# A change to a kernel

A Trainium2 kernel in Tile. Each change is traced through the code before it is run; then its result is given, and at the end why.

## The inputs

From the reference program:

~~~python
D_MODEL = 1024
BATCH = 1
SEQ = 512
DEPTH = 1
DEC_BATCH = 1
DEC_SEQ = 1024
PAST_LEN = 128
HEAD_DIM = 128
A_Q_HEADS = 8
A_KV_HEADS = 2
A_HALF_WINDOW = 128
A_BLOCK = 128
B_GROUPS = ((128, 1), (512, 4), (2048, 16))
B_HEADS = 4
B_BLOCK = 64
D_FF = 4 * D_MODEL
ROPE_THETA = 10000.0
EPS = 1e-6
NEG = -1e30
A_Q = A_Q_HEADS * HEAD_DIM
A_KV = A_KV_HEADS * HEAD_DIM
B_W = B_HEADS * HEAD_DIM
N_B = len(B_GROUPS)
D_IN = A_Q + 2 * A_KV + 3 * N_B * B_W + 2 * D_MODEL
kernel_name = "hybrid_window_dilated_encoder"
_drawn_inputs = setup_inputs
def setup_inputs(seed: int = 0) -> dict:
    key = jax.random.key(seed)
    ks = jax.random.split(key, 14)
    f32 = jnp.float32
    def nrm(k, shape, scale):
        return jax.random.normal(k, shape, f32) * scale
    return {
        "x_prompt": nrm(ks[0], (BATCH, SEQ, D_MODEL), 1.0),
        "x_sample": nrm(ks[1], (DEC_BATCH, DEC_SEQ, D_MODEL), 1.0),
        "w_in": nrm(ks[2], (DEPTH, D_MODEL, D_IN), D_MODEL ** -0.5),
        "sink": nrm(ks[3], (DEPTH, A_Q_HEADS), 0.5),
        "w_a": nrm(ks[4], (DEPTH, A_Q, D_MODEL), A_Q ** -0.5),
        "w_b": nrm(ks[5], (DEPTH, B_W, D_MODEL), B_W ** -0.5),
        "w_o": nrm(ks[6], (DEPTH, D_MODEL, D_MODEL), D_MODEL ** -0.5),
        "g_pre_mix": 1.0 + nrm(ks[7], (DEPTH, D_MODEL), 0.1),
        "g_post_mix": 1.0 + nrm(ks[8], (DEPTH, D_MODEL), 0.1),
        "g_pre_mlp": 1.0 + nrm(ks[9], (DEPTH, D_MODEL), 0.1),
        "g_post_mlp": 1.0 + nrm(ks[10], (DEPTH, D_MODEL), 0.1),
        "w_1": nrm(ks[11], (DEPTH, D_MODEL, D_FF), D_MODEL ** -0.5),
        "w_2": nrm(ks[12], (DEPTH, D_FF, D_MODEL), D_FF ** -0.5),
    }
def setup_inputs(seed=0):
    import zlib
    import numpy as np
    out = dict(_drawn_inputs(seed))
    spreads = {}
    factors = {'sink': 8.0}
    for name, (base, spread) in spreads.items():
        noise = np.random.default_rng([zlib.crc32(name.encode()), seed]).standard_normal(out[name].shape)
        drawn = base * np.exp(spread * noise) if base else spread * noise
        out[name] = __import__('jax').numpy.asarray(drawn.astype(out[name].dtype))
    for name, factor in factors.items():
        out[name] = (out[name] * factor).astype(out[name].dtype)
    return out
~~~

## The kernel

This version passes the check below. Parts that the changes do not touch are left out, as marked.

~~~python
from contextlib import ExitStack
import numpy as np
import concourse.bass as bass
import concourse.tile as tile
from concourse import mybir
from concourse._compat import with_exitstack
F32 = mybir.dt.float32
F32R = mybir.dt.float32r
BF16 = mybir.dt.bfloat16
AF = mybir.ActivationFunctionType
ALU = mybir.AluOpType
PSUM = bass.MemoryType.PSUM
DRAM = bass.MemoryType.DRAM
D = 1024
HD = 128
P = 128
KT = D // P
DFF = 4096
# ... lines 19 to 22 left out
SEQS = (512, 1024)
BIG = 3.0e38
T = sum(SEQS)
OFF = (0, SEQS[0])
NT = T // 512
NR = T // P
def _table():
    half, L = HD // 2, max(SEQS)
    inv = np.power(np.float64(10000.0), -np.arange(half, dtype=np.float64) / half).astype(np.float32)
    ang = (np.arange(L, dtype=np.float32)[None, :] * inv[:, None]).astype(np.float32).astype(np.float64)
# ... lines 33 to 42 left out
    out += [band(p, p, 64), same(4)]
    return np.concatenate(out, 1).astype(np.float32)
M_A, M_1, M_2L, M_3L, M_2S, M_3S, M_END = np.cumsum([0, 384, 256, 384, 128, 128, 128]).tolist()
@with_exitstack
def encoder_kernel(ctx: ExitStack, tc: tile.TileContext, A: dict, outs: dict):
    nc = tc.nc
    w_in, w_a, w_b, w_o, w_1, w_2 = (A[k][0] for k in ("w_in", "w_a", "w_b", "w_o", "w_1", "w_2"))
    xs = [A[k][0].rearrange("(r p) d -> r p d", p=P) for k in ("x_prompt", "x_sample")]
    ys = [outs[k][0].rearrange("(r p) d -> r p d", p=P) for k in ("y_prompt", "y_sample")]
# ... lines 52 to 63 stand in the diff
    nc.sync.dma_start(ident, A["ident"])
    mhalf = fixed.tile([P, 1], F32, name="mhalf")
    nc.vector.memset(mhalf, -0.5)
    nsink = fixed.tile([P, AQ], F32, name="nsink")
    ones = fixed.tile([1, P], F32, name="ones")
    nc.vector.memset(ones, 1.0)
    def bcast(pool, src, n, name, **kw):
        t = pool.tile([P, n], F32, name=name, **kw)
        nc.sync.dma_start(t, bass.AP(tensor=src.tensor, offset=src.offset, ap=[[0, P], [1, n]]))
        return t
    def load_w(src, kt, cols):
        raw = wp.tile([P, kt, cols], F32, tag="raw", name="raw", bufs=2)
        wh = wp.tile([P, kt, cols], F32R, tag="wH", name="wH")
        wl = wp.tile([P, kt, cols], F32R, tag="wL", name="wL")
        nc.sync.dma_start(raw, src.rearrange("(k p) f -> p k f", p=P))
        nc.scalar.activation(wh, raw, AF.Copy)
        nc.gpsimd.tensor_sub(wl, raw, wh.bitcast(F32))
        return wh, wl
    def split(h, l, src):
        nc.scalar.activation(h, src, AF.Copy)
        nc.vector.tensor_sub(l, src, h.bitcast(F32))
    def mm3(out, sh, sl, mh, ml, first, last):
        nc.tensor.matmul(out, sh, mh, start=first, stop=False)
        nc.tensor.matmul(out, sh, ml, start=False, stop=False)
        nc.tensor.matmul(out, sl, mh, start=False, stop=last)
    def mm_tile():
        return ps.tile([P, 512], F32, tag="mm", name="mm")
    def rstd(st):
        nc.vector.tensor_scalar(st[:, 0:1], st[:, 0:1], 1.0 / D, EPS, op0=ALU.mult, op1=ALU.add)
        nc.gpsimd.tensor_tensor(st[:, 2:3], st[:, 0:1], mhalf, op=ALU.pow)
        return st[:, 2:3]
    def rms(pool, src, junk):
        st = pool.tile([P, 3], F32, tag="rs", name="rs", bufs=4)
        nc.scalar.activation(junk, src, AF.Square, accum_out=st[:, 0:1])
        return rstd(st)
    def to_T(pools, xn, hH, hL, cols):
        pts = [p.tile([P, 4, P], F32, tag=tag, name="pt", bufs=4 if tag == "py" else None) for p, tag in pools]
        for b, pt in enumerate(pts):
            for k in range(4):
                nc.tensor.transpose(pt[:, k, :], xn[:, (4 * b + k) * P:(4 * b + k + 1) * P], ident)
        for b, pt in enumerate(pts):
            split(hH[:, 4 * b:4 * b + 4, cols], hL[:, 4 * b:4 * b + 4, cols], pt)
    hpool = tc.alloc_tile_pool(name="hT", bufs=1, reuse_waits="tile")
    hH = hpool.tile([P, KT, T], F32R, name="hH")
    hL = hpool.tile([P, KT, T], F32R, name="hL")
    psb = tc.alloc_tile_pool(name="psb", bufs=2, space=PSUM, reuse_waits="tile")
    aw = tc.alloc_tile_pool(name="aw", bufs=2, side="right", reuse_waits="tile")
    ST = [aw.tile([P, BH, 2, 3, L // P], F32, name=f"ST{i}", bufs=1) for i, L in enumerate(SEQS)]
    ST1 = [aw.tile([P, BH, 2, L // P], F32, name=f"ST1{i}", bufs=1) for i, L in enumerate(SEQS)]
    tab = aw.tile([P, 2, max(SEQS)], F32, name="tab", bufs=1)
    mask = aw.tile([P, M_END], F32, name="mask", bufs=1)
    def qk_tile(which, si, dt):
        return aw.tile([P, 2, SEQS[si]], dt, tag=f"{which}{si}", name=f"{which}{si}", bufs=1)
    held = {}
    def qk_held(which, si, dt):
        if (which, si, dt) not in held:
            held[which, si, dt] = qk_tile(which, si, dt)
        return held[which, si, dt]
    loads, units, last_use, due = [], [], [], []
    def add_load(src, kt, cols):
        loads.append((src, kt, cols))
        last_use.append(None)
        return len(loads) - 1
    def add_unit(ls, fn):
        for n in ls:
            last_use[n] = len(units)
        units.append(fn)
    raws, ws = {}, {}
    def start_load(n):
        src, kt, cols = loads[n]
        raws[n] = wp.tile([P, kt, cols], F32, tag="raw", name="raw", bufs=2)
        nc.sync.dma_start(raws[n], src.rearrange("(k p) f -> p k f", p=P))
    def end_load(n):
        src, kt, cols = loads[n]
        raw = raws.pop(n)
        wh = wp.tile([P, kt, cols], F32R, tag="wH", name="wH")
        wl = wp.tile([P, kt, cols], F32R, tag="wL", name="wL")
        for kk in (slice(0, 2), slice(2, 4)) if n < 2 else (slice(0, kt),):
            nc.scalar.activation(wh[:, kk], raw[:, kk], AF.Copy)
            (nc.vector if n == 1 and kk.start else nc.gpsimd).tensor_sub(wl[:, kk], raw[:, kk], wh[:, kk].bitcast(F32))
        ws[n] = wh, wl
    later = []
    def z_units(n, t, done):
        tk = slice(t * 512, (t + 1) * 512)
        st = {}
        def unit(k):
            if k == 0:
                st["p"] = mm_tile()
            wh, wl = ws[n]
# ... lines 153 to 157 left out
    def rope_units(n, t, which, plane, folded, out):
        si = int(t * 512 >= OFF[1])
        L = SEQS[si]
        R, b = L // P, (t * 512 - OFF[si]) // 512
        tk = slice(b * 512, (b + 1) * 512)
        def done(p):
            whole = qk_held(which, si, F32R if plane is None else F32)
            o = out[si] = whole if plane is None else whole[:, plane]
            zs = aw.tile([P, 512], F32, tag="zs", name="zs")
            zc = aw.tile([P, 512], F32, tag="zc", name="zc", bufs=1)
            ov, cv, sv = zc if plane is None else o[:, tk], zc, zs
            if folded:
                ov = o.rearrange("k (r p) -> k p r", p=P)[:, b * 512 // R:(b + 1) * 512 // R]
                cv, sv = (v.rearrange("k (p r) -> k p r", r=R) for v in (zc, zs))
            later.append(lambda: nc.vector.tensor_mul(zc, p, tab[:, 0, tk]))
            later.append(lambda: nc.vector.tensor_mul(zs[0:64], p[64:128], tab[64:128, 1, tk]))
            later.append(lambda: nc.vector.tensor_mul(zs[64:128], p[0:64], tab[0:64, 1, tk]))
            later.append(lambda: nc.vector.tensor_add(ov, cv, sv))
            if plane is None:
                later.append(lambda: nc.scalar.activation(o[:, 0, tk], zc, AF.Copy))
                later.append(lambda: nc.vector.tensor_sub(o[:, 1, tk], zc, o[:, 0, tk].bitcast(F32)))
        z_units(n, t, done)
    def gate_units(F):
        n = add_load(w_in[:, GB + F * P:GB + (F + 1) * P], KT, P)
        for t in range(NT):
            def done(p, t=t):
                gt = aw.tile([P, 512], F32, tag="zs", name="gt")
                evac(gt, p)
                nc.sync.dma_start(g_dr[F * P:(F + 1) * P, t * 512:(t + 1) * 512], gt)
# ... lines 187 to 196 left out
    def v_units(ls, kind, out, part=None):
        size = lambda s: len(range(s.start, s.stop, s.step or 1))
        todo = [[(si, j, pk)] for si in range(2) for j, pk in enumerate(picks(kind, si))]
# ... lines 200 to 207 left out
        while i < len(joined):
            grp = [joined[i]]
            one = lambda g: len(g) == 1 and size(g[0][2]) == P
# ... lines 211 to 215 left out
    def v_pair(ls, grp, out):
        st = {}
        def unit(jj, q):
# ... lines 219 to 223 left out
            for k in (2 * q, 2 * q + 1):
                wh, wl = ws[ls[k // 4]]
                mm3(st["p"][:m, jj, :], hH[:, k, pk], hL[:, k, pk], wh[:, k % 4, :], wl[:, k % 4, :],
                    k == 0, k == KT - 1)
            if jj == len(grp) - 1 and q == 3:
# ... lines 229 to 232 left out
                if len(grp) == 2:
                    si, j, _ = grp[0][0]
                    nc.scalar.copy(out[si][:, j:j + 2, :], p)
                else:
                    lo = 0
# ... lines 238 to 245 left out
    def evac(out, src):
        ev[0] += 1
        if ev[0] % 2:
            nc.scalar.copy(out, src)
        else:
            nc.vector.tensor_copy(out, src)
    def q_of(t, i):
        return t[:, i * P:(i + 1) * P]
    class Block:
        def __init__(self, hd, si, i):
            self.hd, self.si, self.i = hd, si, i
        def scores(self):
            kind, kT, qT, v, vc, head = (self.hd[x] for x in ("kind", "kT", "qT", "v", "vc", "head"))
            si, i = self.si, self.i
            L = SEQS[si]
# ... lines 261 to 268 left out
                st = aw.tile([P, 3], F32, tag="st", name="st", bufs=4)
# ... lines 270 to 309 left out
        def turn(self):
            sizes = self.sizes
            pt = psb.tile([P, len(sizes), P], F32, tag="pt", name="pt")
            self.pT = pT = aw.tile([P, len(sizes), P], F32, tag="pT", name="pT")
            a = 0
            for b, z in enumerate(sizes):
                nc.tensor.transpose(pt[:z, b, :], self.s[:, a:a + z], ident)
                a += z
            b = 0
            while b < len(sizes):
                e = b + 1
                while e < len(sizes) and sizes[e] == sizes[b]:
                    e += 1
                evac(pT[:sizes[b], b:e], pt[:sizes[b], b:e])
                b = e
# ... lines 325 to 344 left out
        for si, L in enumerate(SEQS):
            n = L // P
            tp = psb.tile([8 * n, P], F32, tag="pt", name="tp")
# ... lines 348 to 368 left out
    GB = AQ * HD + 2 * AKV * HD + 9 * 512
# ... lines 370 to 377 left out
        heads.append(dict(kind=kind, kT=kT, qT={}, v=v, vc=vc, head=head, row=o_row))
# ... lines 379 to 471 left out
    xt, xh = {}, (slice(0, 512), slice(512, D))
    def start_row(r):
        xt[r] = qk_held("kq"[r // 2 % 2], 1, F32)[:, r % 2]
        for cc in xh if r == 0 else (slice(0, D),):
            nc.sync.dma_start(xt[r][:, cc], row(xs, r)[:, cc])
    def norm_row(r):
        x = xt[r]
        junk = aw.tile([P, D], BF16, tag="zs", name="junk")
        if r:
            rs = rms(aw, x, junk)
        else:
            st = aw.tile([P, 3], F32, tag="rs", name="rs", bufs=4)
# ... lines 484 to 488 left out
            rs = rstd(st)
        for cc in (slice(0, D),) if r else xh:
# ... lines 491 to 501 left out
    for cc in xh:
# ... lines 503 to 532 left out
    slot = 0
# ... lines 534 to 557 left out
    pe.__exit__(None, None, None)
    aw.release()
    def gate(F, pool, tag, bufs):
        wh, wl = load_w(w_in[:, GB + F * P:GB + (F + 1) * P], KT, P)
        for t in range(NT):
            gt = pool.tile([P, 512], F32, tag=tag, name="gt", bufs=bufs)
            p = mm_tile()
            tk = slice(t * 512, (t + 1) * 512)
            for k in range(KT):
                mm3(p, wh[:, k], wl[:, k], hH[:, k, tk], hL[:, k, tk], k == 0, k == KT - 1)
            evac(gt, p)
            nc.sync.dma_start(g_dr[F * P:(F + 1) * P, t * 512:(t + 1) * 512], gt)
            yield
    mg = tc.alloc_tile_pool(name="mg", bufs=1, reuse_waits="tile")
    def merge(h, t):
        tk = slice(t * 512, (t + 1) * 512)
        si = int(t * 512 >= OFF[1])
        og = mg.tile([P, 3, 512], F32, tag="og", name="og")
        nc.sync.dma_start(og, o_dr.rearrange("(g p) f -> g p f", p=P)[AQ + h::BH, :, tk].rearrange("g p f -> p g f"))
        fb = mg.tile([P, 3, 512], F32, tag="fb", name="fb")
        src = f_dr[si][h, :, t * 512 - OFF[si]:(t + 1) * 512 - OFF[si]]
        nc.sync.dma_start(fb, bass.AP(tensor=src.tensor, offset=src.offset, ap=[[0, P]] + list(src.ap)))
# ... lines 580 to 582 left out
        nc.sync.dma_start(o_dr[(AQ + h) * P:(AQ + h + 1) * P, tk], og[:, 0])
    units = [(h, t) for t in range(NT) for h in range(BH)]
    for F in range(7, 16):
        for i, _ in enumerate(gate(F, mg, "gt", 2)):
            if units and (F + i) % 2:
                merge(*units.pop(0))
    mg.release()
    m1 = tc.alloc_tile_pool(name="m1", bufs=2, side="right", reuse_waits="tile")
    def load_o(j, t):
        oh = m1.tile([P, 512], F32R, tag="oH", name="oH", bufs=6)
        ol = m1.tile([P, 512], F32R, tag="oL", name="oL", bufs=6)
        raw = m1.tile([P, 512], F32, tag="ro", name="ro", bufs=3)
        nc.sync.dma_start(raw, o_dr[j * P:(j + 1) * P, t * 512:(t + 1) * 512])
        split(oh, ol, raw)
# ... lines 597 to 599 left out
    def sig(sg, b, F, t):
        nc.sync.dma_start(sg, g_dr[(b * KT + F) * P:(b * KT + F + 1) * P, t * 512:(t + 1) * 512])
        nc.scalar.activation(sg, sg, AF.Sigmoid)
        return sg
    hpool.release()
    psb.release()
    act = tc.alloc_tile_pool(name="act", bufs=3, reuse_waits="tile")
    pb = tc.alloc_tile_pool(name="pb", bufs=5, space=PSUM, reuse_waits="tile")
    def act_tile(dt=F32R):
        return (act.tile([P, KT, 512], dt, tag="aH", name="aH"), act.tile([P, KT, 512], dt, tag="aL", name="aL"))
    mT = []
    for t in range(NT):
        mH, mL = act_tile()
        mT.append((mH, mL))
        sa = [sg_tile(0) for _ in range(KT)]
        for br, (j0, j1), w in ((0, (0, AQ), w_a), (1, (AQ, AQ + BH), w_b)):
            acc = [mm_tile() if F < 3 else pb.tile([P, 512], F32, tag="m5", name="m5") for F in range(KT)]
            for j in range(j0, j1):
                wh, wl = load_w(w[(j - j0) * P:(j - j0 + 1) * P, :], 1, D)
                oh, ol = load_o(j, t)
                for F in range(KT):
                    fc = slice(F * P, (F + 1) * P)
                    mm3(acc[F], wh[:, 0, fc], wl[:, 0, fc], oh, ol, j == j0, j == j1 - 1)
            for F in range(KT):
                if br == 0:
                    sg = sig(sa[F], 0, F, t)
                    with tc.high_priority(400):
                        nc.vector.tensor_mul(sg, acc[F], sg)
                else:
                    sg = sig(sg_tile(1), 1, F, t)
                    with tc.high_priority(400):
                        nc.vector.tensor_mul(sg, acc[F], sg)
                    nc.vector.tensor_add(sa[F], sg, sa[F])
# ... lines 633 to 648 stand in the diff
            src, kt, cols = srcs[i]
            wraw[i] = wp.tile([P, kt, cols], F32, tag="raw", name="raw", bufs=2)
            nc.sync.dma_start(wraw[i], src.rearrange("(k p) f -> p k f", p=P))
    def w_split(i):
        if i < len(srcs):
            src, kt, cols = srcs[i]
            raw = wraw.pop(i)
            wh = wp.tile([P, kt, cols], F32R, tag="wH", name="wH")
            wl = wp.tile([P, kt, cols], F32R, tag="wL", name="wL")
            nc.scalar.activation(wh, raw, AF.Copy)
            nc.gpsimd.tensor_sub(wl, raw, wh.bitcast(F32))
            wsp[i] = wh, wl
    class Rows:
        def __init__(self, t):
            self.t = t
            self.sq = [yp.tile([P, 3], F32, tag="sq", name="sq", bufs=8) for _ in range(4)]
            self.yt = [yp.tile([P, D], F32, tag="yt", name="yt", bufs=4) for _ in range(4)]
            self.x, self.rs = {}, {}
        def squares(self, r, c, p, out=None):
            nc.scalar.activation(p if out is None else out, p, AF.Square, accum_out=self.sq[r][:, c:c + 1])
# ... lines 669 to 676 stand in the diff
                nc.gpsimd.tensor_add(st[:, 0:1], st[:, 0:1], st[:, 1:2])
            nc.gpsimd.tensor_scalar(st[:, 0:1], st[:, 0:1], 1.0 / D, EPS, op0=ALU.mult, op1=ALU.add)
            nc.gpsimd.tensor_tensor(st[:, 2:3], st[:, 0:1], mhalf, op=ALU.pow)
# ... lines 680 to 694 stand in the diff
            nc.scalar.activation(self.yt[r], self.x[r], AF.Square, accum_out=st[:, 0:1])
            return st
        def pre_factor(self, r, st):
            self.rs[r] = self.factor(st, False)
# ... lines 699 to 708 stand in the diff
    def py_tile(tag):
        if tag == "mm":
            return mm_tile()
        return pm.tile([P, 512], F32, tag=tag, name="py", bufs=4 if tag == "py" else 1)
    last = None
    mid = tc.manual_schedule()
    mid.__enter__()
    for i in range(3):
        w_start(i)
    w_split(0)
    w_split(1)
# ... lines 720 to 727 stand in the diff
        if last:
            for r in {0: (0, 1), 1: (2,), 2: (3,)}.get(spot, ()):
                last.first(r)
        w_split(i + 2)
        if last and spot < 4:
            last.second(spot)
        wh, wl = wsp.pop(i)
        mH, mL = mT[t]
        for r in (1, 2, 3, 0) if c and end else range(4):
            if kk == 0:
                py[c, r] = py_tile("py" if not c or (end and not r) else "mm" if r else "pt")
            rr = slice(r * P, (r + 1) * P)
            for k in range(2):
                K = 2 * kk + k
                mm3(py[c, r], mH[:, K, rr], mL[:, K, rr], wh[:, k], wl[:, k], K == 0, K == KT - 1)
        if last and 2 <= spot <= 5:
            last.turn(spot - 2, *(("mm", "mm") if spot < 4 else ("pt", "py") if end else ("py", "py")))
        for r in {3: (0, 1), 4: (2,), 5: (3,)}.get(spot, ()):
            cur.evac(r, 0, py[0, r])
        if spot == 7 and not end:
            for r in range(4):
                cur.load_x(r)
                cur.evac(r, 1, py[1, r])
# ... lines 751 to 918 stand in the diff
def kernel(**inputs):
    import concourse.bacc as _bacc
    from concourse.bass_utils import run_bass_kernel_spmd as _run
    nc = _bacc.Bacc("TRN2", target_bir_lowering=False, num_devices=1)
    given = {name: np.ascontiguousarray(inputs[name]) for name in _INS}
    given["ident"] = np.eye(P, dtype=np.float32)
    given["tab"] = _table()
    given["mask"] = _mask()
    arrays, args = {}, {}
    for name, a in given.items():
        arrays[f"in_{name}"] = a
        args[name] = nc.dram_tensor(f"in_{name}", a.shape, mybir.dt.from_np(a.dtype), kind="ExternalInput").ap()
    outs = {name: nc.dram_tensor(f"out_{name}", shape, F32, kind="ExternalOutput").ap() for name, shape in _OUTS}
# ... lines 932 to 934 left out
    return tuple(r.results[0][f"out_{name}"] for name, _ in _OUTS)
~~~

## The check

Each version is built for the chip and then run in the instruction-level simulator with its race detector on. The run must end, and the outputs must be finite and agree with the reference within bounds. A version can fail by a data race, a semaphore race, a deadlock, NaN or inf, wrong values, a read of memory that it has not written, or a refusal by the build. The simulator fills memory that was never written with NaN and refuses most reads of bytes that still belong to an earlier tile. Tile gives a tile its slot at its first write; tiles of one tag take their slots in the order in which the code first writes them, while other ready work may be reordered; a deadlock over slots is found when the kernel is built. The race detector takes semaphore waits and drains, with what follows from them, as order. Queue order serves between TensorE's matmuls and transposes, except in the row-tile case below; on another engine it does not order a compute instruction's write after an earlier compute instruction's read, whatever the distance. It also counts as data races, when nothing orders them, two engines on one PSUM bank and 32-partition quadrant, reads included; two matmuls from different row tiles of one tiling mode into one bank and quadrant; and two Pool instructions in which different Q7 cores both read or both write the same 16 partitions, the cores being counted from each operand's start partition. A wait on an engine's compute instruction covers its earlier compute instructions. Most reads of SBUF or PSUM bytes last written under another tensor's name are refused, padding included.

## Change 1, to the kernel above

~~~diff
--- before.py
+++ after.py
@@ -52,12 +52,14 @@
     R0 = SEQS[0] // P
     row = lambda v, r: v[0][r] if r < R0 else v[1][r - R0]
     fixed = ctx.enter_context(tc.tile_pool(name="fixed", bufs=1))
-    wp = ctx.enter_context(tc.tile_pool(name="wp", bufs=3))
+    wp = tc.alloc_tile_pool(name="wp", bufs=3)
     dram = ctx.enter_context(tc.tile_pool(name="dram", bufs=1, space=DRAM))
     ps = ctx.enter_context(tc.tile_pool(name="ps", bufs=3, space=PSUM))
     o_dr = dram.tile([(AQ + 3 * BH) * P, T], F32, name="o_dr")
     g_dr = dram.tile([2 * D, T], F32, name="g_dr")
     x2_dr = dram.tile([NR, P, D], F32, name="x2_dr")
+    h2_dr = dram.tile([NT, P, KT, 512], F32, name="h2_dr")
+    u_dr = dram.tile([DFF, T], F32, name="u_dr")
     f_dr = [dram.tile([BH, 3, L], F32, name=f"f_dr{i}") for i, L in enumerate(SEQS)]
     s_dr = [dram.tile([BH, 2, L], F32, name=f"s_dr{i}") for i, L in enumerate(SEQS)]
     ident = fixed.tile([P, P], F32, name="ident")
@@ -633,16 +635,12 @@
                     split(mH[:, F, :], mL[:, F, :], sa[F])
     pb.release()
     m1.release()
-    b4 = tc.alloc_tile_pool(name="b4", bufs=1, reuse_waits="tile")
     yp = tc.alloc_tile_pool(name="yp", bufs=1, side="right", reuse_waits="tile")
-    xp = tc.alloc_tile_pool(name="xp", bufs=2, reuse_waits="tile")
     pm = tc.alloc_tile_pool(name="pm", bufs=1, space=PSUM, reuse_waits="tile")
     gpm = bcast(yp, A["g_post_mix"], D, "gpm")
     g2 = bcast(yp, A["g_pre_mlp"], D, "g2")
-    h2 = [tuple(b4.tile([P, KT, 512], F32R, tag=k, name=k) for k in ("bH", "bL"))]
     steps = [(t, c, kk) for t in range(NT) for c in range(2) for kk in range(4)]
     srcs = [(w_o[kk * 256:(kk + 1) * 256, c * 512:(c + 1) * 512], 2, 512) for _, c, kk in steps]
-    srcs += [(w_1[:, 0:P], KT, P), (w_2[0:P, :], 1, D), (w_1[:, P:2 * P], KT, P)]
     wraw, wsp = {}, {}
     def w_start(i):
         if i < len(srcs):
@@ -669,8 +667,8 @@
         def evac(self, r, c, p):
             nc.scalar.copy(self.yt[r][:, c * 512:(c + 1) * 512], p)
             self.squares(r, c, p)
-        def load_x(self, r, at=None):
-            self.x[r] = (yp if r < 2 else xp).tile([P, D], F32, tag="xt", name="xt", bufs=2) if at is None else at
+        def load_x(self, r):
+            self.x[r] = yp.tile([P, D], F32, tag="xt", name="xt", bufs=4)
             nc.sync.dma_start(self.x[r], row(xs, 4 * self.t + r))
         def factor(self, st, both):
             if both:
@@ -680,15 +678,11 @@
             return st[:, 2:3]
         def post_factor(self, r):
             self.rs[r] = self.factor(self.sq[r], True)
-        def post(self, r, p=None):
+        def post(self, r):
             y = self.yt[r]
-            if p is None:
-                nc.vector.scalar_tensor_tensor(y, y, self.rs[r], gpm, op0=ALU.mult, op1=ALU.mult)
-            else:
-                for cc, src in ((slice(0, 512), y[:, 0:512]), (slice(512, D), p)):
-                    nc.vector.scalar_tensor_tensor(y[:, cc], src, self.rs[r], gpm[:, cc], op0=ALU.mult, op1=ALU.mult)
-        def add(self, r, eng):
-            eng.tensor_add(self.x[r], self.x[r], self.yt[r])
+            nc.vector.scalar_tensor_tensor(y, y, self.rs[r], gpm, op0=ALU.mult, op1=ALU.mult)
+        def add(self, r):
+            nc.vector.tensor_add(self.x[r], self.x[r], self.yt[r])
             nc.sync.dma_start(x2_dr[4 * self.t + r], self.x[r])
         def pre_squares(self, r):
             self.st = st = yp.tile([P, 3], F32, tag="rs", name="rs", bufs=4)
@@ -699,10 +693,16 @@
         def pre(self, r):
             nc.vector.scalar_tensor_tensor(self.yt[r], self.x.pop(r), self.rs[r], g2, op0=ALU.mult, op1=ALU.mult)
         def turn(self, r, *banks):
-            to_T([(ps if tag == "mm" else pm, tag) for tag in banks], self.yt[r], *h2[self.t], slice(r * P, (r + 1) * P))
+            hst = yp.tile([P, KT, P], F32, tag="hst", name="hst", bufs=2)
+            for b, tag in enumerate(banks):
+                pt = (ps if tag == "mm" else pm).tile([P, 4, P], F32, tag=tag, name="pt", bufs=4 if tag == "py" else None)
+                for k in range(4):
+                    nc.tensor.transpose(pt[:, k, :], self.yt[r][:, (4 * b + k) * P:(4 * b + k + 1) * P], ident)
+                evac(hst[:, 4 * b:4 * b + 4], pt)
+            nc.sync.dma_start(h2_dr[self.t][:, :, r * P:(r + 1) * P], hst)
         def first(self, r):
             self.post(r)
-            self.add(r, nc.vector)
+            self.add(r)
         def second(self, r):
             self.pre_factor(r, self.pre_squares(r))
             self.pre(r)
@@ -720,8 +720,6 @@
     for i, (t, c, kk) in enumerate(steps):
         end = t == NT - 1
         if (c, kk) == (0, 0):
-            if t:
-                h2.append(act_tile())
             cur, py = Rows(t), {}
         spot = 4 * c + kk
         w_start(i + 3)
@@ -751,168 +749,383 @@
                 cur.post_factor(r)
         if spot == 7:
             last = cur
-    xp.release()
-    ups = [tc.alloc_tile_pool(name="up", bufs=3, reuse_waits="tile")]
+    act.release()
+    wp.release()
     NC = DFF // P
-    un_ = [0]
-    def u_tile(w1, t, eng=nc.gpsimd, at=None, bank="mm"):
-        p = py_tile(bank)
-        for k in range(KT):
-            mm3(p, w1[0][:, k], w1[1][:, k], h2[t][0][:, k], h2[t][1][:, k], k == 0, k == KT - 1)
-        if at is None:
-            up = ups[un_[0] % 5 // 3]
-            un_[0] += 1
-            uh = up.tile([P, 512], F32R, tag="uH", name="uH")
-            ul = up.tile([P, 512], F32R, tag="uL", name="uL")
-        else:
-            uh, ul = at
-        v = ups[0].tile([P, 512], F32, tag="u", name="u", bufs=1)
-        nc.scalar.activation(v, p, AF.Relu)
-        if eng is nc.scalar:
-            eng.activation(v, v, AF.Square)
-        else:
-            eng.tensor_mul(v, v, v)
-        split(uh, ul, v)
-        return uh, ul
-    def mlp_row(r, us, w2s, early=False, first=False):
-        rr = slice(r % 4 * P, (r % 4 + 1) * P)
-        for half in range(2):
-            cc = slice(half * 512, (half + 1) * 512)
-            if not early:
-                p = pf.tile([P, 512], F32, tag="p2", name="p2")
+    HF = NC // 2
+    ws = tc.alloc_tile_pool(name="ws", bufs=1, reuse_waits="tile")
+    ma = tc.alloc_tile_pool(name="ma", bufs=1, reuse_waits="tile")
+    class Split:
+        def __init__(self):
+            self.at = {}
+        def get(self, name, k):
+            return self.at[name](k)
+    def hi_lo(pool, tag, shape, bufs):
+        return (pool.tile(shape, F32R, tag=f"{tag}H", name=f"{tag}H", bufs=bufs),
+                pool.tile(shape, F32R, tag=f"{tag}L", name=f"{tag}L", bufs=bufs))
+    def cut(dst, src, eng):
+        h, l = dst
+        nc.scalar.activation(h, src, AF.Copy)
+        eng.tensor_sub(l, src, h.bitcast(F32))
+    V, G = nc.vector, nc.gpsimd
+    def left(x, y, kt, ss, s4, out, tiles, eng, at):
+        a, b = slice(0, kt), slice(kt, 2 * kt)
+        def sums():
+            eng["S3"].tensor_sub(ss()[:, b], x()[:, a], y()[:, a])
+            eng["S1"].tensor_add(y()[:, a], y()[:, a], y()[:, b])
+            eng["S2"].tensor_sub(ss()[:, a], y()[:, a], x()[:, a])
+            eng["S4"].tensor_sub(s4(), x()[:, b], ss()[:, a])
+        def one(names, tag, src):
+            def go():
+                t = tiles(tag)
+                cut(t, src(), eng[names[0]])
+                for i, n in enumerate(names):
+                    out.at[n] = lambda k, i=i: (t[0][:, i * kt + k], t[1][:, i * kt + k])
+            return go
+        return [(at[0], sums), (at[1], one(("P1", "P2"), "wc", x)), (at[2], one(("P6", "P7"), "wc", ss)),
+                (at[3], one(("P5", "P4"), "wc", y)), (at[4], one(("P3",), "w4", s4))]
+    banks = {}
+    clock = [0]
+    class Quad:
+        def __init__(self, kt, width, done, lhs, rhs):
+            self.kt, self.width, self.done, self.lhs, self.rhs = kt, width, done, lhs, rhs
+        def bank(self):
+            name = min(banks, key=lambda n: banks[n][0])
+            pool, tag = banks[name][1:]
+            banks[name] = (1 << 30, pool, tag)
+            return name, pool.tile([P, 512], F32, tag=tag, name=tag, bufs=1)[:, :self.width]
+        def free(self, name):
+            clock[0] += 1
+            banks[name] = (clock[0],) + banks[name][1:]
+        def mul(self, p, name, first, last):
+            rhs = self.rhs()
+            for k in range(self.kt):
+                sh, sl = self.lhs.get(name, k)
+                mh, ml = rhs.get(name, k)
+                s, e = first and k == 0, last and k == self.kt - 1
+                nc.tensor.matmul(p, sh, mh, start=s, stop=False, skip_group_check=True)
+                nc.tensor.matmul(p, sh, ml, start=False, stop=False, skip_group_check=True)
+                nc.tensor.matmul(p, sl, mh, start=False, stop=e, skip_group_check=True)
+        def keep(self, name, src):
+            t = self.temp(name)
+            nc.scalar.copy(t, src)
+            return t
+        def step(self, name):
+            if name == "P1":
+                self.na, self.a = self.bank()
+                self.mul(self.a, "P1", True, True)
+                self.p1 = self.keep("p1", self.a)
+            elif name == "P2":
+                ne, e = self.bank()
+                self.mul(e, "P2", True, True)
+                self.done(11, self.p1, e)
+                self.free(ne)
+            elif name == "P6":
+                self.mul(self.a, "P6", False, True)
+                self.u2 = self.keep("u2", self.a)
+            elif name == "P7":
+                self.nb, self.b = self.bank()
+                self.mul(self.b, "P7", True, True)
+            elif name == "P5":
+                self.mul(self.a, "P5", False, True)
+                u4 = self.keep("u4", self.a)
+                self.done(22, u4, self.b)
+            elif name == "P4":
+                self.mul(self.b, "P4", False, True)
+                self.done(21, self.u2, self.b)
+                self.free(self.nb)
+            elif name == "P3":
+                self.mul(self.a, "P3", False, True)
+                self.done(12, None, self.a)
+                self.free(self.na)
+    def run(quads):
+        def groups(i, s):
+            if i < len(quads):
+                for at, fn in quads[i][1]:
+                    if at == s:
+                        fn()
+        for s in range(7):
+            groups(0, s)
+        for i in range(len(quads) + 1):
+            q = quads[i][0] if i < len(quads) else None
+            old = quads[i - 1][0] if i else None
+            for s, (who, name) in enumerate(((q, "P1"), (old, "P4"), (old, "P3"), (q, "P2"), (q, "P6"), (q, "P7"), (q, "P5"))):
+                if who:
+                    who.step(name)
+                if q:
+                    for fn in quads[i][2].get(s, ()):
+                        fn()
+                groups(i + 1, s)
+    last.load_x(0)
+    last.evac(0, 1, py[1, 0])
+    last.post_factor(0)
+    pm.release()
+    pw = tc.alloc_tile_pool(name="pw", bufs=1, space=PSUM, reuse_waits="tile")
+    for r in range(5):
+        banks[f"pw{r}"] = (0, pw, f"w{r}")
+    def mv1_groups(t, pool, out):
+        made = {}
+        def start():
+            for n in range(3):
+                made[n] = hi_lo(pool, f"m{n}", [P, 4, 2, 256], 1)
+            made[3] = hi_lo(pool, "m3", [P, 4, 256], 1)
+            for names, n, i in ((("P1", 0, 0), ("P5", 0, 1), ("P2", 1, 0), ("P3", 1, 1), ("P6", 2, 0), ("P7", 2, 1))):
+                out.at[names] = lambda k, n=n, i=i: (made[n][0][:, k, i], made[n][1][:, k, i])
+            out.at["P4"] = lambda k: (made[3][0][:, k], made[3][1][:, k])
+        def load(k):
+            made["raw", k] = raw = ws.tile([P, 2, 512], F32, tag="hr", name="hr", bufs=1)
+            nc.sync.dma_start(raw, h2_dr[t][:, k::4])
+        def sums(k):
+            raw = made["raw", k]
+            x, y = raw[:, 0], raw[:, 1]
+            lo, hi = slice(0, 256), slice(256, 512)
+            made["ss", k] = ss = ws.tile([P, 2, 256], F32, tag="hs", name="hs", bufs=1)
+            V.tensor_sub(ss[:, 1], y[:, hi], x[:, hi])
+            V.tensor_sub(x[:, hi], x[:, hi], x[:, lo])
+            V.tensor_sub(ss[:, 0], y[:, hi], x[:, hi])
+        def part(k, n):
+            at = lambda tl: tuple(v[:, k] for v in tl)
+            if n == 3:
+                t4 = ws.tile([P, 256], F32, tag="h4", name="h4", bufs=1)
+                G.tensor_sub(t4, made["raw", k][:, 1, 0:256], made["ss", k][:, 0])
+                cut(at(made[3]), t4, V)
             else:
-                p = py_tile("py")
-            for i, ((uh, ul), (wh, wl)) in enumerate(zip(us, w2s)):
-                mm3(p, uh[:, rr], ul[:, rr], wh[:, 0, cc], wl[:, 0, cc], i == 0, i == len(us) - 1)
-            if early:
-                nc.scalar.copy(acc[r][:, cc], p)
-            elif first:
-                evac(acc[r][:, cc], p)
+                src = made["ss", k] if n == 2 else made["raw", k][:, n].rearrange("p (i c) -> p i c", i=2)
+                cut(at(made[n]), src, V if n else G)
+        g = [start]
+        for k in range(4):
+            g += [lambda k=k: load(k), lambda k=k: sums(k), lambda k=k: part(k, 0), lambda k=k: part(k, 1),
+                  lambda k=k: part(k, 3), lambda k=k: part(k, 2)]
+        return g
+    def small(names, width):
+        def temp(self_name):
+            return ws.tile([P, 512], F32, tag=self_name, name=self_name, bufs=1)[:, :width]
+        return temp
+    E1 = {"S3": G, "S1": G, "S2": V, "S4": V, "P1": G, "P6": G, "P5": V, "P3": V}
+    def quad1(t, f, rhs):
+        st = {}
+        lhs = Split()
+        def load():
+            for n, c in (("x", f), ("y", f + HF)):
+                st[n] = ws.tile([P, KT, P], F32, tag="raw", name="raw", bufs=4)
+                nc.sync.dma_start(st[n], w_1[:, c * P:(c + 1) * P].rearrange("(k p) f -> p k f", p=P))
+        def room():
+            st["ss"] = ws.tile([P, KT, P], F32, tag="ss", name="ss", bufs=2)
+            st["s4"] = ws.tile([P, 4, P], F32, tag="s4", name="s4", bufs=2)
+        def tiles(tag):
+            return hi_lo(ws, tag, [P, KT, P] if tag == "wc" else [P, 4, P], 4 if tag == "wc" else 2)
+        def done(which, kept, p):
+            c, half = (f if which < 20 else f + HF), (which % 10 - 1)
+            if which in (11, 21):
+                pass
+            key = "uc" if which < 20 else "ud"
+            if key not in st:
+                st[key] = ws.tile([P, 512], F32, tag=key, name=key, bufs=2)
+                st[key, "n"] = 0
+            cc = slice(half * 256, half * 256 + 256)
+            u = st[key][:, cc]
+            if which == 12:
+                nc.scalar.activation(u, p, AF.Relu)
+                V.tensor_mul(u, u, u)
             else:
-                nc.vector.tensor_add(acc[r][:, cc], acc[r][:, cc], p)
-    def load_w2(c):
-        return load_w(w_2[c * P:(c + 1) * P, :], 1, D)
-    spare = act_tile(F32)
-    acc = [v.rearrange("p (r h) c -> p r (h c)", h=2)[:, r] for v in spare for r in range(4)]
-    w1, w2 = wsp[len(steps)], wsp[len(steps) + 1]
+                V.tensor_add(u, kept, p)
+                V.scalar_tensor_tensor(u, u, 0.0, u, op0=ALU.max, op1=ALU.mult)
+            st[key, "n"] += 1
+            if st[key, "n"] == 2:
+                nc.sync.dma_start(u_dr[c * P:(c + 1) * P, t * 512:(t + 1) * 512], st[key])
+        q = Quad(4, 256, done, lhs, lambda: rhs)
+        q.temp = small(None, 256)
+        g = [(0, room)] + left(lambda: st["x"], lambda: st["y"], 4, lambda: st["ss"], lambda: st["s4"], lhs, tiles, E1,
+                               (0, 2, 4, 6, 6))
+        return q, g, load
+    rhs1 = [Split() for _ in range(NT)]
+    todo = [quad1(t, f, rhs1[t]) for t in range(NT) for f in range(HF)]
+    prep = mv1_groups(0, ma, rhs1[0])
+    todo[0][2]()
+    for g in prep[:2]:
+        g()
+    todo[1][2]()
+    for g in prep[2:]:
+        g()
+    extra = [dict() for _ in todo]
+    def put(i, s, fn):
+        extra[i].setdefault(s, []).append(fn)
+    for i in range(len(todo)):
+        if i + 2 < len(todo):
+            put(i, 0, todo[i + 2][2])
     for r in range(4):
-        last.squares(r, 1, py[1, r], last.yt[r][:, 512:])
-    for r in range(4):
-        last.load_x(r, acc[r + 4] if r > 1 else None)
-    for r in range(4):
-        last.post_factor(r)
-    last.post(0, py[1, 0])
-    last.add(0, nc.vector)
-    last.pre_factor(0, last.pre_squares(0))
-    last.post(1, py[1, 1])
-    last.add(1, nc.gpsimd)
-    u = [u_tile(w1, 0, nc.scalar, bank="pt")]
-    last.pre(0)
-    last.post(2, py[1, 2])
-    last.add(2, nc.vector)
-    u.append(u_tile(w1, 1, nc.scalar, bank="py"))
-    last.turn(0, "mm", "mm")
-    mlp_row(0, [u[0]], [w2], True)
-    last.pre_factor(1, last.pre_squares(1))
-    last.pre(1)
-    mlp_row(1, [u[0]], [w2], True)
-    last.pre_factor(2, last.pre_squares(2))
-    last.post(3, py[1, 3])
-    last.add(3, nc.vector)
-    last.pre(2)
-    mlp_row(2, [u[0]], [w2], True)
-    mlp_row(3, [u[0]], [w2], True)
-    last.turn(1, "mm", "mm")
-    last.pre_factor(3, last.pre_squares(3))
-    last.pre(3)
-    for r in range(4, 8):
-        if r > 5:
-            last.turn(r - 4, "mm", "mm")
-        mlp_row(r, [u[1]], [w2], True)
-    w_split(len(steps) + 2)
-    u.append(u_tile(w1, 2, nc.scalar))
-    mid.__exit__(None, None, None)
-    yp.release()
-    pm.release()
-    pf = tc.alloc_tile_pool(name="pf", bufs=5, space=PSUM, reuse_waits="tile")
-    ups.append(tc.alloc_tile_pool(name="up1", bufs=2, reuse_waits="tile"))
+        def tail_a(r=r):
+            last.load_x(r)
+            last.evac(r, 1, py[1, r])
+            last.post_factor(r)
+        if r:
+            put(0, 1 + r, tail_a)
+        put(1, 1 + r, lambda r=r: last.first(r))
+        put(2, 1 + r, lambda r=r: last.second(r))
+        put(3, 1 + r, lambda r=r: last.turn(r, "mm", "mm"))
+    right = {}
+    def swap():
+        yp.release()
+        right["mb"] = tc.alloc_tile_pool(name="mb", bufs=1, side="right", reuse_waits="tile")
+    put(4, 0, swap)
+    for t in (1, 2):
+        n = len(mv1_groups(t, ma, Split()))
+        for j in range(n):
+            def later_(t=t, j=j):
+                if j == 0:
+                    right["g", t] = mv1_groups(t, right["mb"] if t == 1 else ma, rhs1[t])
+                right["g", t][j]()
+            i0 = (t - 1) * HF + 5
+            put(i0 + j // 3, 1 + 2 * (j % 3), later_)
+    rhs2 = [Split() for _ in range(8)]
+    pools = {}
+    def load2(j, kk):
+        ts = []
+        for h in range(2):
+            raw = pools["s"].tile([P, 2, 512], F32, tag="wr", name="wr", bufs=2)
+            f = 16 * h + 2 * j + kk
+            nc.sync.dma_start(raw, w_2[f * P:(f + 1) * P, :].rearrange("p (i c) -> p i c", i=2))
+            ts.append(raw)
+        pools["raw", j, kk] = ts
+    def mv2_groups(j):
+        out = rhs2[j]
+        made = {}
+        def start(n):
+            mp = pools["m"]
+            if n < 3:
+                made[n] = tuple(mp.tile([P, 2, 2, 512], F32R, tag="mp", name="mp", bufs=10) for _ in range(2))
+                for i, name in enumerate((("P1", "P5"), ("P2", "P3"), ("P6", "P7"))[n]):
+                    out.at[name] = lambda k, n=n, i=i: (made[n][0][:, k, i], made[n][1][:, k, i])
+            else:
+                made[3] = tuple(mp.tile([P, 2, 512], F32R, tag="m4", name="m4", bufs=4) for _ in range(2))
+                out.at["P4"] = lambda k: (made[3][0][:, k], made[3][1][:, k])
+        def sums(kk):
+            x, y = pools["raw", j, kk]
+            made["ss", kk] = ss = pools["s"].tile([P, 2, 512], F32, tag="ws", name="wss", bufs=2)
+            G.tensor_sub(ss[:, 1], y[:, 1], x[:, 1])
+            G.tensor_sub(x[:, 1], x[:, 1], x[:, 0])
+            V.tensor_sub(ss[:, 0], y[:, 1], x[:, 1])
+        def part(kk, n):
+            if n not in made:
+                start(n)
+            at = tuple(v[:, kk] for v in made[n])
+            x, y = pools["raw", j, kk]
+            if n == 3:
+                t4 = pools["s"].tile([P, 512], F32, tag="w4s", name="w4s", bufs=1)
+                V.tensor_sub(t4, y[:, 0], made["ss", kk][:, 0])
+                cut(at, t4, G)
+            else:
+                cut(at, made["ss", kk] if n == 2 else (x, y)[n], V if n else G)
+        g = []
+        for kk in range(2):
+            g += [lambda kk=kk: load2(j, kk), lambda kk=kk: sums(kk), lambda kk=kk: part(kk, 0), lambda kk=kk: part(kk, 1),
+                  lambda kk=kk: part(kk, 3)]
+        g += [lambda kk=kk: part(kk, 2) for kk in range(2)]
+        return g
+    E2 = {"S3": G, "S1": G, "S2": V, "S4": V, "P1": V, "P6": V, "P5": V, "P3": G}
+    rows_of = u_dr.rearrange("(h j k p) t -> j h p k t", h=2, j=8, p=P)
+    rss = {}
+    def quad2(j, rp):
+        st = {}
+        lhs = Split()
+        tk = slice(rp * 256, rp * 256 + 256)
+        def load():
+            st["raw"] = raw = pools["s"].tile([P, 4, 256], F32, tag="ur", name="ur", bufs=2)
+            for h in range(2):
+                nc.sync.dma_start(raw[:, 2 * h:2 * h + 2], rows_of[j, h][:, :, tk])
+        def room():
+            st["ss"] = pools["s"].tile([P, 4, P], F32, tag="us", name="us", bufs=1)
+            st["s4"] = pools["s"].tile([P, 2, P], F32, tag="u4", name="u4s", bufs=1)
+        def tiles(tag):
+            return hi_lo(pools["s"], tag, [P, 4, P] if tag == "wc" else [P, 2, P], 4 if tag == "wc" else 2)
+        def done(which, kept, p):
+            r, cc = 2 * rp + which // 20, slice((which % 10 - 1) * 512, (which % 10) * 512)
+            y = acc[r][:, cc]
+            if j == 0:
+                if which == 12:
+                    nc.scalar.copy(y, p)
+                else:
+                    V.tensor_add(y, kept, p)
+            else:
+                if kept is not None:
+                    G.tensor_add(y, y, kept)
+                V.tensor_add(y, y, p)
+        q = Quad(2, 512, done, lhs, lambda: rhs2[j])
+        def temp(name):
+            return pools["s"].tile([P, 512], F32, tag=name, name=name, bufs=1)
+        q.temp = temp
+        g = [(0, room)] + left(lambda: st["raw"][:, :, 0:P], lambda: st["raw"][:, :, P:], 2, lambda: st["ss"],
+                               lambda: st["s4"], lhs, tiles, E2, (0, 2, 4, 6, 6))
+        return q, g, load
+    todo1 = todo
+    run([(q, g, x) for (q, g, _), x in zip(todo1, extra)])
+    right["mb"].release()
+    ma.release()
+    ws.release()
+    pools["s"] = sp = tc.alloc_tile_pool(name="sp", bufs=1, reuse_waits="tile")
+    pools["m"] = mp = tc.alloc_tile_pool(name="mp", bufs=1, reuse_waits="tile")
     ap_ = tc.alloc_tile_pool(name="acc", bufs=1, side="right", reuse_waits="tile")
-    acc += [ap_.tile([P, D], F32, name=f"acc{r}") for r in range(8, NR)]
+    acc = [ap_.tile([P, D], F32, name=f"acc{r}") for r in range(NR)]
     gpf = bcast(ap_, A["g_post_mlp"], D, "gpf")
-    for c in range(NC - 2):
-        w2 = load_w2(c) if c else w2
-        w1 = load_w(w_1[:, (c + 1) * P:(c + 2) * P], KT, P) if c else wsp[len(steps) + 2]
-        un = []
-        for t in range(NT):
-            un.append(u_tile(w1, t))
-            if c == NC - 3 and t == NT - 1:
-                break
-            for r in range(4 * t, 4 * t + 4) if c or t == NT - 1 else ():
-                mlp_row(r, [u[t]], [w2], first=c == 0)
-        held, u = u[-1], un
-    w2s = [load_w2(NC - 2)]
-    w1 = load_w(w_1[:, (NC - 1) * P:], KT, P)
-    w2s.append(load_w2(NC - 1))
-    un = [u_tile(w1, 0, nc.scalar)]
-    xr = b4.tile([P, 4, D], F32, tag="bH", name="xr")
-    w2x = b4.tile([P, 3, 1, D], F32R, tag="bL", name="w2x")
-    raw = wp.tile([P, 1, D], F32, tag="raw", name="raw", bufs=2)
-    nc.sync.dma_start(raw[:, 0], w_2[(NC - 3) * P:(NC - 2) * P, :])
-    nc.scalar.activation(w2x[:, 0], raw, AF.Copy)
-    nc.gpsimd.tensor_sub(w2x[:, 1], raw, w2x[:, 0].bitcast(F32))
-    rss = {}
     def squares(r):
         st = ap_.tile([P, 4], F32, tag="rs", name="rs", bufs=4)
-        junk = ups[0].tile([P, D], BF16, tag="u", name="junk", bufs=1)
-        if r < NR - 1:
-            nc.scalar.activation(junk, acc[r], AF.Square, accum_out=st[:, 0:1])
-            return st
-        for half in range(2):
-            cc = slice(half * 512, (half + 1) * 512)
-            nc.scalar.activation(junk[:, cc], acc[r][:, cc], AF.Square, accum_out=st[:, half:half + 1])
-        nc.gpsimd.tensor_add(st[:, 0:1], st[:, 0:1], st[:, 1:2])
+        junk = sp.tile([P, D], BF16, tag="ws", name="junk", bufs=2)
+        nc.scalar.activation(junk, acc[r], AF.Square, accum_out=st[:, 0:1])
         return st
     def factor(r, st):
         nc.gpsimd.tensor_scalar(st[:, 0:1], st[:, 0:1], 1.0 / D, EPS, op0=ALU.mult, op1=ALU.add)
         nc.gpsimd.tensor_tensor(st[:, 2:3], st[:, 0:1], mhalf, op=ALU.pow)
         rss[r] = st[:, 2:3]
-    def finish(r):
+    def finish(r, xr):
         c0, c1 = slice(0, 512), slice(512, D)
         for cc in (c0, c1):
             nc.vector.scalar_tensor_tensor(acc[r][:, cc], acc[r][:, cc], rss[r], gpf[:, cc], op0=ALU.mult, op1=ALU.mult)
         for cc, eng in ((c0, nc.gpsimd), (c1, nc.vector)):
-            eng.tensor_add(acc[r][:, cc], acc[r][:, cc], xr[:, r % 4, cc])
+            eng.tensor_add(acc[r][:, cc], acc[r][:, cc], xr[:, cc])
         for cc in (c1, c0):
             nc.sync.dma_start(row(ys, r)[:, cc], acc[r][:, cc])
-    ctx.enter_context(tc.manual_schedule())
-    un.append(u_tile(w1, 1, nc.scalar, (w2x[:, 2, 0, 0:512], w2x[:, 2, 0, 512:])))
-    un_[0] += 1
-    for r in range(4):
-        nc.sync.dma_start(xr[:, r], x2_dr[r])
-    for t in range(NT):
-        for r in range(4 * t, 4 * t + 4):
-            if t == NT - 1:
-                mlp_row(r, [held, u[t], un[t]], [(w2x[:, 0], w2x[:, 1])] + w2s)
-            else:
-                mlp_row(r, [u[t], un[t]], w2s)
-            st = squares(r)
-            if r == NR - 1:
-                factor(r, st)
-            if r:
-                finish(r - 1)
-                if r + 3 < NR:
-                    nc.sync.dma_start(xr[:, (r - 1) % 4], x2_dr[r + 3])
-            if r < NR - 1:
-                factor(r, st)
-            if r == 3:
-                un.append(u_tile(w1, 2, nc.scalar))
-    finish(NR - 1)
-    pf.release()
+    todo = [quad2(j, rp) for j in range(8) for rp in range(6)]
+    extra = [dict() for _ in todo] + [dict()]
+    prep = mv2_groups(0)
+    todo[0][2]()
+    for g in prep:
+        g()
+    todo[1][2]()
+    for i in range(len(todo)):
+        if i + 2 < len(todo):
+            put(i, 0, todo[i + 2][2])
+    for j in range(1, 8):
+        n = 12
+        gs = {}
+        def later2(j=j, k=0, gs=gs):
+            if not gs:
+                gs[0] = mv2_groups(j)
+            gs[0][k]()
+        spots = [(0, 3), (1, 1), (1, 3), (1, 5), (2, 1), (2, 3), (3, 1), (3, 3), (3, 5), (4, 1), (5, 6), (5, 6)]
+        for k, (q, s) in enumerate(spots):
+            put(6 * (j - 1) + q, s, lambda later2=later2, k=k: later2(k=k))
+    xrs = {}
+    def load_xr(rp):
+        xrs[rp] = mp.tile([P, 2, D], F32, tag="mp", name="xr", bufs=10)
+        nc.sync.dma_start(xrs[rp], x2_dr[2 * rp:2 * rp + 2].rearrange("r p d -> p r d"))
+    def end_a(r):
+        factor(r, squares(r))
+    for rp in range(6):
+        put(42 + max(rp - 1, 0), 1, lambda rp=rp: load_xr(rp))
+        if rp < 5:
+            put(43 + rp, 3, lambda rp=rp: end_a(2 * rp + 1))
+            put(43 + rp, 4, lambda rp=rp: end_a(2 * rp))
+            put(43 + rp, 5, lambda rp=rp: finish(2 * rp + 1, xrs[rp][:, 1]))
+            put(43 + rp, 6, lambda rp=rp: finish(2 * rp, xrs[rp][:, 0]))
+    run([(q, g, x) for (q, g, _), x in zip(todo, extra)])
+    for r in (11, 10):
+        end_a(r)
+        finish(r, xrs[5][:, r - 10])
+    mid.__exit__(None, None, None)
+    pw.release()
     ap_.release()
-    ups[1].release()
-    ups[0].release()
-    b4.release()
-    act.release()
+    mp.release()
+    sp.release()
 _INS = ["x_prompt", "x_sample", "w_in", "sink", "w_a", "w_b", "w_o", "g_pre_mix", "g_post_mix",
         "g_pre_mlp", "g_post_mlp", "w_1", "w_2"]
 _OUTS = [("y_prompt", (1, 512, 1024)), ("y_sample", (1, 1024, 1024))]
~~~

### Trace

1. Hunks in order.
- H1: `wp` becomes releasable; DRAM tiles `h2_dr` [3,128,8,512] and `u_dr` [4096,1536] are added.
- H2: `b4`, `xp`, `h2` and three extra `srcs` go.
- H3, H4: `xt` moves to `yp` with bufs=4; `post` and `add` are simplified.
- H5: `turn` evacuates into `hst` (yp, bufs 2) and stores to `h2_dr`.
- H6: the `act_tile()` for `h2` goes.
- H7: `act` and `wp` are released. The MLP becomes seven-product quads with pools `ws`, `ma`, `mb`, `sp`, `mp`, `acc` and PSUM pool `pw` (w0..w4). The tail of tile t=2 is spread over quads 0-3.

2. PSUM at `pm.release()`. With `end` true, c=1 puts py[1,0] in "pt" (pm) and py[1,1..3] in "mm" (ps). `last.evac(0, 1, py[1, 0])` precedes the release. The `py[0, r]` tiles are evacuated at spots 3-5. `pw` 5 banks plus `ps` 3 banks make 8. `tail_a` reads py[1,1..3] in quad 0, before `turn(r, "mm", "mm")` in quad 3 takes those slots.

3. `xt` slots. Rows of t=1 are popped by `second` at spots 0-3 of t=2, so all four slots are free for t=2's loads. Each t=2 row runs load_x, `first`, `second`, `turn` in quads 0-3, and `swap` follows at quad 4.

4. `h2_dr` order. h2_dr[0] and [1] are written by `last.turn` during t=1 and t=2. h2_dr[2] is written in quad 3 and loaded from i0=21. Every column block r=0..3 is stored before its first read.

5. Bank rotation. Quad 0: P1 takes pw0, P2 takes pw1 and frees it, P7 takes pw2. Quad 1: P1 takes pw3, then old P4 and P3 free pw2 and pw0. At most three are held, of five. The continued P6, P5, P3 use `start=False` on a bank with only one group, so the written-bits stay set.

6. Algebra. With A11=x[a], A12=x[b], A21=y[a], A22=y[b], `sums` gives S3=A11−A21, S1=A21+A22, S2=S1−A11, S4=A12−S2. The left factors are P1=A11, P2=A12, P6=S2, P7=S3, P5=S1, P4=A22, P3=S4. On the right, x[hi] becomes T1=B12−B11, ss0=T2=B22−T1, ss1=T3=B22−B12. `t4 = y[lo] − ss0` is B21−T2, so P4 carries the negated sign.
- C11 = P1+P2.
- C12 = P1+P6+P5+P3, in bank a.
- C22 = u4+P7.
- C21 = u2+P7+P4, which is U3−A22(T2−B21).

All four match Winograd's form. `h2_dr[t][:, k::4]` gives K tiles k and k+4, matching halves a and b. In phase 2, `rows_of` row h·2048+j·256+k·128+p matches `f = 16*h + 2*j + kk`.

7. Temps. `p1` is written at s0 and read at s3. `u2` is written at s4 and read at the next s1. `u4` is read at once. One slot each is enough.

8. Tag "wc" (4 slots, 3 tiles per quad). For quad 1, x1 takes slot 3 at s2 of iteration 0. ss1 reuses x0's slot at s4, after P2 at s3. y1 reuses ss0's slot at s6, after P7 at s5. In iteration 1, x2 reuses y0's slot at s2, after old P4 at s1. No wait points forward.

9. Right-hand tiles for t=1. `n` is 25, so j=0..24 sit at quads 5..13, in `mb`, allocated at quad 4. Quad 16 first reads them. The sizing call `mv1_groups(t, ma, Split())` never runs `start`, so it allocates nothing.

10. Right-hand tiles for t=2. `i0 = (t - 1) * HF + 5` is 21, and the pool is `ma`, tags m0..m3 with bufs 1. Do those slots still serve t=0? Quad 15's last reads, P4 and P3, are issued in iteration 16. The first write, `part(0, 0)`, is j=3 at quad 22. The slots are released by then.

11. Phase-1 staging. "hr" and "hs" have one slot. load(k+1) follows part(k,2), and `sums(k+1)` writes ss after part(k,2) read it. "uc" is filled at P2 and the next iteration's P3; the next quad's "uc" begins at s3, using the second slot. "raw" (4) for quad i+2 is loaded at s0 of iteration i, after quad i's raw was cut in iteration i−1.

12. Phase-2 tag "mp" (10 slots). j=0 takes slots 0-5. For j=1, made[0] and made[1] take 6-9. made[2] needs a pair of j=0's slots and is placed at `(5, 6)`. The last P1 of j=0 is quad 5 s0 and the last P5 is s6, and extras run after the step, so the slots are free. For j=2, made[0] at quad 7 s5 reuses j=0's made[0], last read at quad 5. made[1] at quad 8 reuses j=0's made[1], last read by P3 in iteration 6 s2. "m4" (4): j=2's write at quad 8 s3 follows j=0's P4 in iteration 6.

13. "ws" (2 slots) holds ss for kk=0,1 until `(5, 6)`. The next `sums` comes at the next quad+1. "wr" (2): load kk=1 at (3,1) follows part(0,3) at (2,3), and part(kk,2) reads only ss. `junk` uses "ws" from quad 43, after quad 41's parts.

14. `xr` tiles are allocations 48-53. In strict rotation rp 0 and 1 at quad 42 s1 would take slots 8, 9. Allocations 38, 39 are j=6's made[1], read by old P3 at s2 of iteration 42. The DMA is issued at s1 on the sync queue and would then wait for that P3. Does P3 need anything behind it on that queue? Its operands were cut in iteration 40 and 41, and old P4 and `done(21)` need no DMA. That wait would end. This holds if slots come from a free pool too, since j=6's made[2] was overwritten but its made[0] (last read quad 41) is free. Later `xr` tiles take made[1] and finished `xr` slots; j=7 holds six slots, leaving four, and at most three `xr` are live.

15. Finish order. Quad 42+rp completes at s2 of iteration 43+rp, and `end_a` starts at s3. For j=0 each `acc` quarter is written fresh.

16. SBUF, limit about 208 KiB. Phase 1 `ws`, in KiB: hr 4, hs 2, h4 1, raw 16, ss 8, s4 4, wc 32, w4 8, uc/ud 8, temps 6, total 89. `ma` is 56. `mb` 56 gives 201; `yp` (8+16+16+8 plus stats) gives about 193.4. Phase 2: `sp` has wr 8, ws 8, w4s 2, ur 8, us 2, u4 2 (shared tag), wc 16, w4 4, p1 2, u2 2, total 54. `mp` is 96, `acc` 52.1, total about 202.1. `fixed` adds ident 512, ones 512 and two small tiles, near 1.1 KiB. The peak of these two phases is about 208,100 bytes against about 212,800.

17. Operands. GpSimd touches SBUF only; `V.tensor_add(u, kept, p)` has one PSUM input. The shared "u4" tag holds s4 and temp u4 in one slot. s4 of quad i+1 is written at s0 by VectorE and is released only by the cut at groups s6. Temp u4 of quad i is written by ScalarE in the P5 step at s6, before that cut. `nc.scalar.copy(t, src)` needs s4's slot, while the cut's `nc.scalar.activation(h, src, AF.Copy)` that releases it stands behind it on ScalarE, under `manual_schedule`. The cut's GpSimd subtraction needs `h` as well. In iteration 0: s4 of quad 0 is cut in the prologue, s4 of quad 1 takes the slot at s0, and u4 of quad 0 waits. Phase 1 names its tag "s4" and avoids this.

18. Weighing. Steps 2-16 close, with space tight. Step 17 gives a cycle on tag "u4" in `sp`, bufs=1: a ScalarE copy waits for a slot freed by a later ScalarE instruction. It is certain if the manual schedule keeps written order, and the build should report a deadlock over slots.

Verdict before the run: it deadlocks (chance of passing: 10 in 100).

### Result

The version deadlocked.

~~~text
DeadlockException: Deadlock detected!
Tile ur_20830 (needed by I-20831, InstDMACopy from kernel.py::1035) is waiting for a slot of tag 'ur' (without tag= or offset=, a tile's tag is its name) of pool 'sp' (bufs=2); all of that tag's slots are held by ur_20726, ur_20760.
Tile u4_20810 (needed by I-20811, InstTensorCopy from kernel.py::811) is waiting for a slot of tag 'u4' (without tag= or offset=, a tile's tag is its name) of pool 'sp' (bufs=1); all of that tag's slots are held by u4s_20764.
If the tiles on a line above must be live at the same time, raise bufs= for their tag or give some of them another tag.
  line 1145, in kernel: with tile.TileContext(nc) as tc:
~~~

## Trying a fix

Step 17 found it: u4_20810 is the copy's temp, u4s_20764 is `st["s4"]` of the next quad, both on one-slot tag `u4` of `sp`. The `ur` line follows from it. Only `room` needs another tag; `ws` already separates these tiles.

~~~diff
--- before.py
+++ after.py
@@ -1036,5 +1036,5 @@
         def room():
             st["ss"] = pools["s"].tile([P, 4, P], F32, tag="us", name="us", bufs=1)
-            st["s4"] = pools["s"].tile([P, 2, P], F32, tag="u4", name="u4s", bufs=1)
+            st["s4"] = pools["s"].tile([P, 2, P], F32, tag="s4", name="u4s", bufs=1)
         def tiles(tag):
             return hi_lo(pools["s"], tag, [P, 4, P] if tag == "wc" else [P, 2, P], 4 if tag == "wc" else 2)
~~~

The P5 copy then needs only the previous quad's `u4`, already read by `done(22)`. One `s4` slot suffices: its cut at s6 precedes the next write at s0. The waiting `ur` load follows that same group. The new slot costs 1 KiB, bringing about 208,100 bytes to about 209,100 of about 212,800. The `mp` and `xr` slots recount without a forward wait. A hidden race or wrong value in phase 2 remains the main risk. Chance of passing: 80 in 100.

The patched version passed the check.

The run confirms that the shared one-slot tag was the whole fault: phase 2 builds, and the race and value checks pass. The patched version was not run on a chip. The patch cures the fault for the check and adds no order. It gives up 1 KiB per partition of `sp` and no part of the change. Renaming the P5 temp's tag instead would serve too, at the same 1 KiB: the temp's own slot takes 2 KiB, and the slot left to `st["s4"]` shrinks from 2 KiB to 1 KiB.

## Why change 1 failed

The rule that decides the case is that tiles which share a tag and must be live together need a slot each; it comes from the message's own advice. Under `manual_schedule` the written order stands, so a copy cannot wait for a slot that only a later instruction on its own engine frees. Before the change, these lines did not exist: the MLP took its tiles from `u_tile` and `mlp_row`, with no quads and no temporaries tagged by product.

On a chip. The build stops while the instructions are being ordered, so no program exists and nothing reaches a chip.

The trace in hindsight. Step 17 decided it; the result settles step 18's doubt about written order under `manual_schedule`. Steps 4, 8 and 15 hold.

False steps:
- 2: py[1,0] is not in "pt". With `end` true and r=0, `not c or (end and not r)` holds, so its tag is "py". The pool is still `pm`, so the conclusion stands.
- 3: `last.load_x(0)` runs before quad 0, not in quads 0-3. All four `xt` slots are free by then, so the conclusion stands.
- 12: the places for j=2 are read one entry late in `spots`. made[0] is first written at quad 7 s3, made[1] at quad 7 s5 and "m4" at quad 8 s1. All still follow j=0's last reads in iteration 6.
- 13: load kk=1 is at (2,3) and part(0,3) at (2,1), not (3,1) and (2,3). The order is as stated.
- 14: P3's operands were not cut "in iteration 40 and 41". Quad 41's s4 is cut in iteration 40, and j=6's made[1] in iterations 31 and 33. That wait would still end.

None of these bears on the verdict. Step 16's `fixed` size rested partly on the left-out `AQ`. The trace missed the 'ur' wait.

To carry over. When a change allocates temporaries by a name passed as tag (`tag=name`), list every literal tag in the same pool for a collision. For each shared tag, count its slots against the tiles that are live at once in the written order. Under a manual schedule, on an engine that it orders, no first write may wait for a slot that is freed only by an instruction which stands behind that write on its engine or depends on it.
